# A change to a kernel

A Trainium2 kernel in Tile. Each change is traced through the code before it is run; then its result is given, and at the end why.

## The inputs

From the reference program:

~~~python
D_MODEL = 1024
BATCH = 1
SEQ = 512
DEPTH = 1
N_META = 16
EPS = 1e-6
DA_HEADS = 4
DA_HEAD_DIM = 64
DA_V_DIM = 2 * DA_HEAD_DIM
DA_WIDTH = DA_HEADS * DA_V_DIM
ROPE_THETA = 500000.0
ROPE_DIM = DA_HEAD_DIM // 4
Q_BLOCK = 128
GLA_HEADS = 4
GLA_DK = 64
GLA_DV = 128
GLA_WIDTH = GLA_HEADS * GLA_DV
GLA_GATE_RANK = 16
GLA_TAU = 16.0
GLA_CHUNK = 64
MIX_WIDTH = DA_WIDTH + GLA_WIDTH
IN_SIZES = (DA_HEADS * 2 * DA_HEAD_DIM, DA_HEADS * 2 * DA_HEAD_DIM, DA_WIDTH, GLA_HEADS * GLA_DK, GLA_HEADS * GLA_DK, GLA_WIDTH, GLA_WIDTH, GLA_GATE_RANK, GLA_GATE_RANK)
IN_WIDTH = sum(IN_SIZES)
PEER_HEADS = 8
PEER_NKEYS = 128
PEER_EXPERTS = PEER_NKEYS * PEER_NKEYS
PEER_KEY_DIM = 128
PEER_TOPK = 16
PEER_BLOCK = 256
GRID_W = 64
CTX_LEN = 256
D_FOURIER = 256
FOURIER_GROUPS = 4
D_CONV = 256
CONV_WIDTH = 31
N_NA_HEADS = 8
NA_HEAD_DIM = 64
D_NA = N_NA_HEADS * NA_HEAD_DIM
WIN_ROWS = 8
WIN_COLS = 16
QKV_START = D_FOURIER + 2 * D_CONV
KV_START = QKV_START + D_NA
N_MOD = 6
def setup_inputs(seed=0):
    out = dict(first_inputs(seed))
    for name, value in second_inputs(seed + 1).items():
        if name != "x":
            out[name + "_2"] = value
    return out
def setup_inputs(seed=0):
    import zlib
    import numpy as np
    out = dict(_drawn_inputs(seed))
    spreads = {}
    factors = {'da_subln_w': 3.25,
     'gla_gate_b_f': 2.976,
     'gla_gate_b_b': 3.168,
     'gla_norm_w': 3.85,
     'final_norm_w': 2.989,
     'norm1_g_2': 3.514,
     'conv_dw_b_2': 24.358,
     'conv_norm_g_2': 18.743,
     'conv_norm_b_2': 43.986,
     'conv_pw_b_2': 39.244,
     'na_rpb_2': 8.0,
     'norm2_g_2': 3.369,
     'ln2_w': 2.859}
    for name, (base, spread) in spreads.items():
        noise = np.random.default_rng([zlib.crc32(name.encode()), seed]).standard_normal(out[name].shape)
        drawn = base * np.exp(spread * noise) if base else spread * noise
        out[name] = jnp.asarray(drawn.astype(out[name].dtype))
    for name, factor in factors.items():
        out[name] = (out[name] * factor).astype(out[name].dtype)
    return out
~~~

## The kernel

This version passes the check below. Parts that the changes do not touch are left out, as marked.

~~~python
from contextlib import ExitStack
import numpy as np
import concourse.bass as bass
import concourse.tile as tile
from concourse import mybir
F32 = mybir.dt.float32
F32R = mybir.dt.float32r
BF16 = mybir.dt.bfloat16
I32 = mybir.dt.int32
U32 = mybir.dt.uint32
AF = mybir.ActivationFunctionType
OP = mybir.AluOpType
AX = mybir.AxisListType
PSUM = bass.MemoryType.PSUM
DRAM = bass.MemoryType.DRAM
D = 1024
KT = 8
N = 512
META = 16
T = N + META
EPS = 1e-6
LN_EPS = 1e-5
# ... lines 23 to 27 left out
COFF = {}
_o = 0
for _n, _w in COLS:
    COFF[_n] = (_o, _w)
    _o += _w
NCOL = _o
# ... lines 34 to 48 left out
    dq, dk, dv, gq, gk, gv, gr, zf, zb = np.split(w, np.cumsum([512, 512, 512, 256, 256, 512, 512, 16])[:8], axis=1)
    qk = np.concatenate([np.concatenate([gq[:, h * 64:h * 64 + 64], gk[:, h * 64:h * 64 + 64]], 1) for h in range(4)], 1)
    o['w1t'] = _ktile(np.concatenate([dq, dk, qk, gr], 1), 128)
    o['w1z'] = _ktile(np.concatenate([zf, zb], 1), 32)[0]
    o['w1v'] = np.concatenate([_ktile(dv, 512), _ktile(gv, 512)], 0).reshape(2, 128, 4, 1024).transpose(0, 2, 1, 3).copy()
    g2 = np.zeros((128, 4, 128), np.float32)
# ... lines 55 to 60 left out
    def col(v):
        return v.reshape(-1, 128).T
    gb = np.concatenate([i['gla_gate_b_f'][0].reshape(4, 64).T, i['gla_gate_b_b'][0].reshape(4, 64).T], 0)
    cols = dict(ln1=col(i['ln1_w'][0]), subln=col(i['da_subln_w'][0]), glanorm=col(i['gla_norm_w'][0]), gateb=gb,
                ln2=col(i['ln2_w'][0]), fin1=col(i['final_norm_w']), n1g=col(i['norm1_g_2'][0]),
                n2g=col(i['norm2_g_2'][0]), fin2=col(i['final_norm_g_2']), adab=col(i['ada_b_2'][0]),
                dwb=col(i['conv_dw_b_2'][0]), cng=col(i['conv_norm_g_2'][0]), cnb=col(i['conv_norm_b_2'][0]),
                pwb=col(i['conv_pw_b_2'][0]),
                dw=np.concatenate([i['conv_dw_w_2'][0][:, :128].T, i['conv_dw_w_2'][0][:, 128:].T], 1),
# ... lines 70 to 95 left out
    hf = np.zeros((128, 3), np.float32)
# ... lines 97 to 149 left out
def program(tc, a, dbg=None):
    dbg = dbg or {}
    nc = tc.nc
    V, S, PE, G = nc.vector, nc.scalar, nc.tensor, nc.gpsimd
    top = ExitStack()
    const = top.enter_context(tc.tile_pool(name="const", bufs=1))
    def dump(name, ap):
        if name in dbg:
            nc.sync.dma_start(dbg[name], ap)
    ident = const.tile([128, 128], F32, name="ident")
    nc.sync.dma_start(ident, a['ident'])
    cols = const.tile([128, NCOL], F32, name="cols")
    nc.sync.dma_start(cols, a['cols'])
    ones = const.tile([128, 128], F32, name="ones")
    V.memset(ones, 1.0)
    half = const.tile([128, 3], F32, name="half")
    nc.sync.dma_start(half, a['half'])
    biases = {}
    def cconst(v):
        if v not in biases:
            t = const.tile([128, 1], F32, name=f"c{len(biases)}")
            V.memset(t, v)
            biases[v] = t
        return biases[v]
    def col(name, k=0):
        o = COFF[name][0] + k
        return cols[:, o:o + 1]
    def mm3(out, lhs, rhs, first, last):
        PE.matmul(out, lhs[0], rhs[0], start=first, stop=False)
        PE.matmul(out, lhs[0], rhs[1], start=False, stop=False)
        PE.matmul(out, lhs[1], rhs[0], start=False, stop=last)
# ... lines 181 to 185 left out
    def split(hi, lo, raw):
        S.copy(hi, raw)
        V.tensor_sub(lo, raw, hi.bitcast(F32))
    def wsplit(pool, src, n=1024, bufs=4, tag="w", rbufs=3):
        raw = pool.tile([128, n], F32, name=tag + "raw", bufs=rbufs)
        nc.sync.dma_start(raw, src)
        hi = pool.tile([128, n], F32R, name=tag + "hi", bufs=bufs)
        lo = pool.tile([128, n], F32R, name=tag + "lo", bufs=bufs)
        split(hi, lo, raw)
        return hi, lo
    def rstd_of(pool, ps, n, feat, eps, tag="rs", bufs=1):
        y = pool.tile([128, n], F32, name=tag + "y", bufs=bufs)
        b = pool.tile([128, n], F32, name=tag + "b", bufs=bufs)
        S.activation(y, ps, AF.Ln, bias=cconst(eps), scale=1.0 / feat)
        S.activation(y, y, AF.Exp, scale=-0.5)
        V.tensor_mul(b, y, y)
        V.scalar_tensor_tensor(b, ps, eps * feat, b, op0=OP.add, op1=OP.mult)
        V.tensor_scalar(b, b, -0.5 / feat, 1.5, op0=OP.mult, op1=OP.add)
# ... lines 204 to 217 stand in the diff
    W2 = ap1.tile([128, 4, N], F32, name="W2")
    km = ap1.tile([128, 4, META], F32, name="km")
# ... lines 220 to 258 stand in the diff
                for k in range(KT):
                    w_ = (wh[:, k * 128:k * 128 + 128], wl[:, k * 128:k * 128 + 128])
                    for hf in range(2):
                        sl = slice(hf * 264, hf * 264 + 264)
                        mm3(p[:, hf, :264], w_, (xh[:, k, sl], xl[:, k, sl]), k == 0, k == KT - 1)
            else:
                p = psB()
# ... lines 266 to 275 stand in the diff
                S.activation(w1v[:, 0:264], p[:, 0, :264], AF.Copy, scale=half[:, 2:3])
                S.activation(w1v[:, 264:512], p[:, 1, :248], AF.Copy, scale=half[:, 2:3])
                w2v = W2[:, h]
                V.tensor_copy(w2v[0:64, 0:264], p[64:128, 0, :264])
                V.tensor_copy(w2v[0:64, 264:512], p[64:128, 1, :248])
                V.tensor_copy(km[0:64, h], p[64:128, 1, 248:264])
# ... lines 282 to 287 stand in the diff
            for k in range(KT):
                w_ = (wh[:, k * 32:k * 32 + 32], wl[:, k * 32:k * 32 + 32])
# ... lines 290 to 426 stand in the diff
            for h in range(2):
                p = psB()
                for b in range(4):
# ... lines 430 to 449 stand in the diff
                        for b in range(4):
                            sl = slice(b * 128, b * 128 + 128)
                            PE.matmul(p[:, sl], XK[:, h, sl], X[:, h, sl], start=True, stop=True)
                        p4 = p.rearrange("p (a b) -> p a b", a=4)
# ... lines 454 to 460 left out
                    elif s == 128:
                        p = psB()
                        for j in range(4):
                            i = j ^ 1
                            PE.matmul(p[:, j * 128:j * 128 + 128], XK[:, h, j * 128:j * 128 + 128],
                                      X[:, h, i * 128:i * 128 + 128], start=True, stop=True)
                        for j in range(4):
# ... lines 468 to 487 stand in the diff
            V.tensor_copy(sm[0:64, :, 0:META - 1], LG[0:64, hs, N + 1:T])
            d = 1
            while d < META:
                s2 = gp.tile([128, 2, META], F32, name="sm2", bufs=2)
                V.tensor_copy(s2, sm)
                V.tensor_add(sm[:, :, 0:META - d], s2[:, :, 0:META - d], s2[:, :, d:META])
                d *= 2
            S.activation(sm, sm, AF.Exp, scale=1.0 / 16)
            V.tensor_mul(sm, sm, km[:, hs])
            X = gp.tile([128, 2, N], F32, name="X", bufs=2)
# ... lines 498 to 519 stand in the diff
        PE.matmul(pn, ones, sq, start=k == 0, stop=k == KT - 1)
    hp_ = top.enter_context(tc.tile_pool(name="h", bufs=1, side="right"))
    h1 = hp_.tile([128, KT, N], F32, name="h1")
    hnp = ExitStack()
    hpool = hnp.enter_context(tc.tile_pool(name="hn", bufs=1, side="right"))
# ... lines 525 to 533 stand in the diff
            p = psB()
            for k in range(KT):
# ... lines 536 to 542 stand in the diff
            split(hn[0][:, k], hn[1][:, k], xp[:, k])
        for g in range(2):
            p = psB()
# ... lines 546 to 559 stand in the diff
    gnat = up.tile([128, 128], F32, name="gnat")
    iota = rp.tile([128, 128], F32, name="iota")
    nc.sync.dma_start(iota, a['iota'])
    ts = rp.tile([128, 4, 16, 16], F32, name="ts")
    ti = rp.tile([128, 4, 16, 16], U32, name="ti")
    with ExitStack() as es:
        wp = es.enter_context(tc.tile_pool(name="wq", bufs=1))
        skey = wp.tile([128, 16, 128], F32, name="skey")
        nc.sync.dma_start(skey, a['skey'])
        for j in range(16):
            wh, wl = wsplit(wp, a['peerq'][j], bufs=2)
# ... lines 571 to 591 left out
    def route(nt):
# ... lines 593 to 596 left out
        t1 = ts[:, nt, 1:16:2]
# ... lines 598 to 620 left out
        V.tensor_tensor(ab[1], bits[2], bits[3], op=OP.subtract)
        V.scalar_tensor_tensor(ab[1], bp2, 64.0, ab[1], op0=OP.is_lt, op1=OP.mult)
        V.tensor_tensor(ab[1], ab[1], bits[3], op=OP.add)
# ... lines 624 to 635 left out
        V.tensor_tensor(g, bs, bs[:, :, 0:1].to_broadcast([128, 8, 16]), op=OP.subtract)
        S.activation(g, g, AF.Exp)
        z = rp.tile([128, 8], F32, name="gz")
        V.reduce_sum(z, g, AX.X)
# ... lines 640 to 645 stand in the diff
        for j, t in enumerate((i1, i2, g)):
            PE.transpose(p[:, j * 128:j * 128 + 128], t, ident)
        trt = rp.tile([128, 3, 128], F32, name="trt", bufs=2)
        S.copy(trt, p[:, :384].rearrange("p (a b) -> p a b", a=3))
        neg = rp.tile([128, 2, 128], F32, name="neg", bufs=2)
        S.mul(neg, trt[:, 0:3:2], -1.0)
        for n0 in range(0, 128, 64):
            gs = rp.tile([128, 128, 64], F32, name="gs", bufs=2)
            for n1 in range(0, 64, 8):
                oa = rp.tile([128, 8, 128], F32, name="oa", bufs=2)
                ob = rp.tile([128, 8, 128], F32, name="ob", bufs=3)
                m = n0 + n1
                V.tensor_tensor(oa, iota[:, None, :].to_broadcast([128, 8, 128]),
# ... lines 659 to 665 stand in the diff
                        V.tensor_scalar(ob[:, q], iota, trt[:, 0, n:n + 1], trt[:, 2, n:n + 1], op0=OP.is_equal,
                                        op1=OP.mult)
                for q0 in range(0, 8, 4):
                    p = psR.tile([128, 512], F32, name="pg", bufs=4)
# ... lines 670 to 672 left out
            for q in range(0, 128, 32):
                nc.sync.dma_start(gd[q:q + 32, :, nt * 128 + n0:nt * 128 + n0 + 64].rearrange("a b n -> b a n"),
                                  gs[:, q:q + 32])
    for nt in range(3):
        spread(nt)
    i1, i2, g = route(3)
# ... lines 679 to 685 stand in the diff
    def prep_u(i):
        if i < 128:
            us[i] = wsplit(up, a['ut'][i], bufs=2, tag="u")
    def upass(i):
        wh, wl = us.pop(i)
# ... lines 691 to 706 left out
    vp = pe.enter_context(tc.tile_pool(name="vp", bufs=1))
    po = [[psO.tile([128, 512], F32, name=f"po{n}{d}") for d in range(2)] for n in range(3)]
    def prep_v(i):
# ... lines 710 to 713 left out
        wh, wl = wsplit(vp, a['v'][i * 128:i * 128 + 128], bufs=2, tag="v")
# ... lines 715 to 724 left out
    def vpass(i):
        wh, wl, ch, cl = vs.pop(i)
# ... lines 727 to 735 left out
        r = vp.tile([128, D], F32, name="gr", bufs=3)
        G.indirect_dma_start(r, None, src, bass.IndirectOffsetOnAxis(ap=idx[:, j:j + 1], axis=0))
        return r
    def gather_u(j):
        r = gath(a['u'], j)
        V.tensor_tensor_reduce(out=junk, in0=r, in1=hnat, scale=1.0, scalar=0.0, op0=OP.mult, op1=OP.add,
                               accum_out=aact[:, j:j + 1])
# ... lines 743 to 749 left out
    def gathers():
# ... lines 751 to 755 left out
        for j in range(128):
            gather_v(j)
            yield
    with tc.manual_schedule(engines={nc.vector.engine}):
# ... lines 760 to 772 stand in the diff
            if i >= NG - 1 and i < 127:
                upass(i + 1)
                prep_v(i + 1)
            vpass(i)
        for _ in gth:
            pass
    V.tensor_add(acc[0], acc[0], acc[1])
    for n in range(4):
        if n < 3:
            o = vp.tile([128, D], F32, name="gr", bufs=3)
# ... lines 783 to 786 left out
        for g in range(2):
            p = psU.tile([128, 512], F32, name="pu")
            for k in range(4):
                kk = 4 * g + k
# ... lines 791 to 795 left out
    dump('h2', h1)
    b2 = ExitStack()
    psx = ExitStack()
    ps = psx.enter_context(tc.tile_pool(name="ps2", bufs=1, space=PSUM))
# ... lines 800 to 826 stand in the diff
    V.tensor_add(mod, mod, cols[:, ab:ab + 48])
    V.tensor_add(modc, modc, cols[:, ab:ab + 16])
    scl = cp.tile([128, 3, KT], F32, name="scl")
    for j, (m, g) in enumerate(((mod[:, 8:16], 'n1g'), (modc[:, 8:16], 'n1g'), (mod[:, 32:40], 'n2g'))):
        o = COFF[g][0]
        V.scalar_tensor_tensor(scl[:, j], m, 1.0, cols[:, o:o + 8], op0=OP.add, op1=OP.mult)
    def modulated(pool, src, n, sc_, sh, hi, lo):
        pn = psB()
        for k in range(KT):
            norm_sum(pool, src[:, k], k, pn[:, :n])
        rs = rstd_of(pool, pn[:, :n], n, D, EPS)
# ... lines 838 to 842 left out
    with ExitStack() as es:
        fp = es.enter_context(tc.tile_pool(name="fin1", bufs=1))
        pn = psB()
        for k in range(KT):
            norm_sum(fp, h1[:, k], k, pn)
        rs = rstd_of(fp, pn, N, D, EPS)
# ... lines 849 to 852 left out
    np_ = nst.enter_context(tc.tile_pool(name="na", bufs=1))
    qz = np_.tile([128, 8, N], F32, name="qz")
# ... lines 855 to 865 left out
    with ExitStack() as es:
        lp = es.enter_context(tc.tile_pool(name="lat", bufs=1, side="right"))
        wp = es.enter_context(tc.tile_pool(name="w2", bufs=1, side="right"))
# ... lines 869 to 877 left out
        for j in (4, 5, 6, 7, 8, 9, 10, 11, 2, 3, 0, 1):
# ... lines 879 to 882 left out
            if j < 2:
                pv = p.rearrange("p (c r) -> p r c", r=8)
# ... lines 885 to 898 left out
        ws = [wsplit(wp, a['w2v'][c]) for c in range(4)]
# ... lines 900 to 915 left out
        ws = [wsplit(wp, a['w2u'][c]) for c in range(2)]
# ... lines 917 to 926 left out
    mixp = mp.enter_context(tc.tile_pool(name="mix2", bufs=1, side="right"))
    mix = [mixp.tile([128, KT, N], F32R, name=f"mx{j}") for j in range(2)]
    pc_ = "p (r c) -> p c r"
    with ExitStack() as es:
        vp = es.enter_context(tc.tile_pool(name="conv", bufs=1, side="right"))
# ... lines 932 to 949 left out
        rs = rstd_of(vp, p, N, 256, LN_EPS, tag="cr")
# ... lines 951 to 962 left out
        fp = es.enter_context(tc.tile_pool(name="fou", bufs=1, side="right"))
# ... lines 964 to 988 left out
        ap_ = es.enter_context(tc.tile_pool(name="natt", bufs=1, side="right"))
# ... lines 990 to 993 left out
            bias = ap_.tile([128, 256], F32, name="bias", bufs=4)
# ... lines 995 to 1030 left out
        with tc.tile_pool(name="dbgp", bufs=1) as dbp:
# ... lines 1032 to 1036 left out
        wp = es.enter_context(tc.tile_pool(name="wo2", bufs=1, side="right"))
# ... lines 1038 to 1046 left out
    with ExitStack() as es:
        lp = es.enter_context(tc.tile_pool(name="ml", bufs=1, side="right"))
        with ExitStack() as e2:
            hp2 = e2.enter_context(tc.tile_pool(name="ml1", bufs=1, side="right"))
# ... lines 1051 to 1055 left out
            sq = lp.tile([128, 32, N], F32, name="sq")
# ... lines 1057 to 1122 left out
~~~

## The check

Each version is built for the chip and then run in the instruction-level simulator with its race detector on. The run must end, and the outputs must be finite and agree with the reference within bounds. A version can fail by a data race, a semaphore race, a deadlock, NaN or inf, wrong values, a read of memory that it has not written, or a refusal by the build. The simulator fills memory that was never written with NaN and refuses most reads of bytes that still belong to an earlier tile. Tile gives a tile its slot at its first write; tiles of one tag take their slots in the order in which the code first writes them, while other ready work may be reordered; a deadlock over slots is found when the kernel is built.

## Change 1, to the kernel above

~~~diff
--- before.py
+++ after.py
@@ -204,14 +204,17 @@
         V.tensor_mul(y, y, b)
         return y
     act1 = ExitStack()
-    ap1 = act1.enter_context(tc.tile_pool(name="act1", bufs=1))
-    ps = act1.enter_context(tc.tile_pool(name="ps1", bufs=1, space=PSUM))
+    ap1 = act1.enter_context(tc.tile_pool(name="act1", bufs=1, side="right"))
+    ps1 = ExitStack()
+    ps = ps1.enter_context(tc.tile_pool(name="ps1", bufs=1, space=PSUM))
+    dram = top.enter_context(tc.tile_pool(name="dram", bufs=1, space=DRAM))
+    md = dram.tile([2, 6144], F32, name="md")
     def psA():
         return ps.tile([128, 2, 512], F32, name="psA", bufs=2)
     def psB():
         return ps.tile([128, 512], F32, name="psB", bufs=4)
-    qraw = ap1.tile([128, 4, N], F32, name="qraw")
-    kraw = ap1.tile([128, 4, T], F32, name="kraw")
+    qz = ap1.tile([128, 4, 2, N], F32, name="qz")
+    kr = ap1.tile([128, 4, T], F32, name="kr")
     dv = ap1.tile([128, 5, 512], F32, name="dv")
     gv = ap1.tile([128, 5, 512], F32, name="gv")
     W1 = ap1.tile([128, 4, N], F32, name="W1")
@@ -220,39 +223,115 @@
     gr = ap1.tile([128, 4, N], F32, name="gr")
     LG = ap1.tile([128, 4, T], F32, name="LG")
     lam = ap1.tile([128, 1], F32, name="lam")
-    V.memset(dv[:, 4, :], 0.0)
-    V.memset(gv[:, 4, :], 0.0)
-    V.memset(km, 0.0)
     with ExitStack() as es:
-        xp = es.enter_context(tc.tile_pool(name="xn", bufs=1, side="right"))
-        wp = es.enter_context(tc.tile_pool(name="w1", bufs=2, side="right"))
-        xT = xp.tile([128, KT, T], F32, name="xT")
-        for k in range(0, KT, 2):
-            nc.sync.dma_start(xT[:, k:k + 2], a['xT'][:, k:k + 2])
-        lv = xp.tile([128, 4, 64], F32, name="lv")
-        G.dma_start(lv, bass.AP(tensor=a['lamv'].tensor, offset=a['lamv'].offset, ap=[[0, 128], [64, 4], [1, 64]]))
-        lp = xp.tile([128, 2, 64], F32, name="lp")
-        V.tensor_mul(lp, lv[:, 0:4:2], lv[:, 1:4:2])
-        ls = xp.tile([128, 2], F32, name="ls")
-        V.reduce_sum(ls, lp, AX.X)
-        S.activation(ls, ls, AF.Exp)
-        V.tensor_sub(lam, ls[:, 0:1], ls[:, 1:2])
-        V.tensor_scalar(lam, lam, 0.8 - 0.6, -1.0, op0=OP.add, op1=OP.mult)
-        pn = psA()
-        for k in range(KT):
-            sq = xp.tile([128, T], F32, name="sq", bufs=2)
-            S.activation(sq, xT[:, k], AF.Square)
-            for hf in range(2):
-                PE.matmul(pn[:, hf, :264], ones, sq[:, hf * 264:hf * 264 + 264], start=k == 0, stop=k == KT - 1)
-        rs = rstd_of(xp, pn[:, :, :264], T, D, EPS)
+        xp = es.enter_context(tc.tile_pool(name="xn", bufs=1))
+        wp = es.enter_context(tc.tile_pool(name="w1", bufs=2))
         xh = xp.tile([128, KT, T], F32R, name="xh")
         xl = xp.tile([128, KT, T], F32R, name="xl")
-        for k in range(KT):
-            t = xp.tile([128, T], F32, name="xr", bufs=2)
-            V.scalar_tensor_tensor(t, xT[:, k], col('ln1', k), rs, op0=OP.mult, op1=OP.mult)
-            split(xh[:, k], xl[:, k], t)
+        sil = xp.tile([128, KT, 2], F32, name="sil")
+        def ada_load(j, kk):
+            w = wp.tile([128, 2, 512], F32, name="aw", bufs=4)
+            nc.sync.dma_start(w, a['ada'][j, kk].rearrange("p (a b) -> p a b", a=2))
+            return w
+        def ada_row(j, p, n):
+            r = wp.tile([2, 512], F32, name="ar", bufs=2)
+            S.copy(r[:n], p[:n])
+            nc.sync.dma_start(md[0:n, j * 512:j * 512 + 512], r[:n])
+        with ExitStack() as e2:
+            xq = e2.enter_context(tc.tile_pool(name="x0", bufs=1))
+            xT = xq.tile([128, KT, T], F32, name="xT")
+            for k in range(0, KT, 2):
+                nc.sync.dma_start(xT[:, k:k + 2], a['xT'][:, k:k + 2])
+            for j, n in enumerate(('c', 'cctx')):
+                o = COFF[n][0]
+                S.activation(sil[:, :, j], cols[:, o:o + 8], AF.Silu)
+            V.memset(dv[:, 4, :], 0.0)
+            V.memset(gv[:, 4, :], 0.0)
+            V.memset(km, 0.0)
+            G.memset(qz[64:128, :, 0], 0.0)
+            G.memset(qz[0:64, :, 1], 0.0)
+            lv = xq.tile([128, 4, 64], F32, name="lv")
+            G.dma_start(lv, bass.AP(tensor=a['lamv'].tensor, offset=a['lamv'].offset, ap=[[0, 128], [64, 4], [1, 64]]))
+            lp = xq.tile([128, 2, 64], F32, name="lp")
+            V.tensor_mul(lp, lv[:, 0:4:2], lv[:, 1:4:2])
+            ls = xq.tile([128, 2], F32, name="ls")
+            V.reduce_sum(ls, lp, AX.X)
+            S.activation(ls, ls, AF.Exp)
+            V.tensor_sub(lam, ls[:, 0:1], ls[:, 1:2])
+            V.tensor_scalar(lam, lam, 0.8 - 0.6, -1.0, op0=OP.add, op1=OP.mult)
+            pn = psA()
+            for k in range(KT):
+                sq = xq.tile([128, T], F32, name="sq", bufs=2)
+                S.activation(sq, xT[:, k], AF.Square)
+                for hf in range(2):
+                    PE.matmul(pn[:, hf, :264], ones, sq[:, hf * 264:hf * 264 + 264], start=k == 0, stop=k == KT - 1)
+            for j in range(2):
+                p = psB()
+                for kk in range(4):
+                    w = ada_load(j, kk)
+                    for k2 in range(2):
+                        k = 2 * kk + k2
+                        PE.matmul(p[:2], sil[:, k], w[:, k2], start=k == 0, stop=k == KT - 1)
+                ada_row(j, p, 2)
+            rs = rstd_of(xq, pn[:, :, :264], T, D, EPS)
+            for k in range(KT):
+                t = xq.tile([128, T], F32, name="xr", bufs=2)
+                V.scalar_tensor_tensor(t, xT[:, k], col('ln1', k), rs, op0=OP.mult, op1=OP.mult)
+                split(xh[:, k], xl[:, k], t)
+        sp = es.enter_context(tc.tile_pool(name="s1", bufs=1))
+        rope = sp.tile([128, 2, T], F32, name="rope")
+        nc.sync.dma_start(rope, a['rope'])
+        ropeP = sp.tile([128, 128], F32, name="ropeP")
+        nc.sync.dma_start(ropeP, a['ropeP'])
+        g2 = sp.tile([128, 4, 128], F32, name="g2")
+        nc.sync.dma_start(g2, a['g2'])
+        def ada_steps():
+            for j in range(2, 12):
+                n = 2 if j < 4 else 1
+                accs = [sp.tile([128, 512], F32, name=f"aa{q}", bufs=2) for q in range(n)]
+                for kk in range(4):
+                    w = ada_load(j, kk)
+                    for k2 in range(2):
+                        k = 2 * kk + k2
+                        for q in range(n):
+                            if k == 0:
+                                V.tensor_scalar(accs[q], w[:, k2], sil[:, k, q:q + 1], None, op0=OP.mult)
+                            else:
+                                V.scalar_tensor_tensor(accs[q], w[:, k2], sil[:, k, q:q + 1], accs[q], op0=OP.mult,
+                                                       op1=OP.add)
+                    yield
+                for q in range(n):
+                    p = psB()
+                    PE.matmul(p[:2], ones[:, :2], accs[q], start=True, stop=True)
+                    r = wp.tile([2, 512], F32, name="ar", bufs=2)
+                    S.copy(r[:1], p[:1])
+                    nc.sync.dma_start(md[q:q + 1, j * 512:j * 512 + 512], r[:1])
+        ada = ada_steps()
+        def ada_go(n):
+            for _ in range(n):
+                next(ada, None)
+        def halves(ap):
+            return ap.rearrange("p (a b) -> p a b", a=2)
+        def rotate(raw, j):
+            if j < 4:
+                p = psB()
+                PE.matmul(p, ropeP, raw[:, :N], start=True, stop=True)
+                t1 = sp.tile([128, T], F32, name="t1", bufs=2)
+                V.tensor_mul(t1[:, :N], p, rope[:, 1, :N])
+                V.tensor_mul(raw[:, :N], raw[:, :N], rope[:, 0, :N])
+                V.tensor_add(qz[0:64, j, 0], t1[0:64, :N], raw[0:64, :N])
+                V.tensor_add(qz[64:128, j, 1], t1[64:128, :N], raw[64:128, :N])
+            else:
+                p = psA()
+                for hf in range(2):
+                    PE.matmul(p[:, hf, :264], ropeP, raw[:, hf * 264:hf * 264 + 264], start=True, stop=True)
+                t1 = sp.tile([128, T], F32, name="t1", bufs=2)
+                V.tensor_mul(halves(t1), p[:, :, :264], halves(rope[:, 1]))
+                V.tensor_mul(raw, raw, rope[:, 0])
+                V.tensor_add(kr[:, j - 4], t1, raw)
+        later = []
         def projT(j):
-            wh, wl = wsplit(wp, a['w1t'][j])
+            wh, wl = wsplit(wp, a['w1t'][j], bufs=3)
             full = 4 <= j < 12
             if full:
                 p = psA()
@@ -266,10 +345,16 @@
                 for k in range(KT):
                     w_ = (wh[:, k * 128:k * 128 + 128], wl[:, k * 128:k * 128 + 128])
                     mm3(p, w_, (xh[:, k, :N], xl[:, k, :N]), k == 0, k == KT - 1)
+            while later:
+                later.pop()()
             if j < 4:
-                S.mul(qraw[:, j], p, 0.125)
+                raw = sp.tile([128, T], F32, name="raw", bufs=2)
+                S.mul(raw[:, :N], p, 0.125)
+                later.append(lambda: rotate(raw, j))
             elif j < 8:
-                S.copy(kraw[:, j - 4].rearrange("p (a b) -> p a b", a=2), p[:, :, :264])
+                raw = sp.tile([128, T], F32, name="raw", bufs=2)
+                S.copy(halves(raw), p[:, :, :264])
+                later.append(lambda: rotate(raw, j))
             elif j < 12:
                 h = j - 8
                 w1v = W1[:, h]
@@ -282,6 +367,7 @@
                 V.tensor_copy(w2v[64:128, :], w1v[0:64, :])
             else:
                 S.activation(gr[:, j - 12], p, AF.Silu)
+            ada_go(3)
         def projz():
             wh, wl = wsplit(wp, a['w1z'], 256, tag="wz", bufs=1, rbufs=1)
             p = psA()
@@ -290,137 +376,145 @@
                 for hf in range(2):
                     sl = slice(hf * 264, hf * 264 + 264)
                     mm3(p[:32, hf, :264], w_, (xh[:, k, sl], xl[:, k, sl]), k == 0, k == KT - 1)
-            z = xp.tile([128, T], F32, name="z")
-            V.memset(z, 0.0)
-            S.copy(z[:32].rearrange("p (a b) -> p a b", a=2), p[:32, :, :264])
-            g2 = xp.tile([128, 4, 128], F32, name="g2")
-            nc.sync.dma_start(g2, a['g2'])
-            for h in range(4):
-                p = psA()
-                for hf in range(2):
-                    PE.matmul(p[:, hf, :264], g2[:, h], z[:, hf * 264:hf * 264 + 264], start=True, stop=True)
-                zz = xp.tile([128, T], F32, name="zz", bufs=2)
-                e = xp.tile([128, T], F32, name="ze", bufs=2)
-                S.activation(zz.rearrange("p (a b) -> p a b", a=2), p[:, :, :264], AF.Identity, bias=col('gateb', h))
-                S.activation(e, zz, AF.Abs)
-                S.activation(e, e, AF.Exp, scale=-1.0)
-                S.activation(e, e, AF.Ln, bias=cconst(1.0))
-                V.scalar_tensor_tensor(LG[:, h], zz, 0.0, e, op0=OP.min, op1=OP.subtract)
+            z = sp.tile([128, T], F32, name="z")
+            G.memset(z, 0.0)
+            S.copy(halves(z[:32]), p[:32, :, :264])
+            def gates():
+                e = sp.tile([128, 4, T], F32, name="ze")
+                for h in range(4):
+                    p = psA()
+                    for hf in range(2):
+                        PE.matmul(p[:, hf, :264], g2[:, h], z[:, hf * 264:hf * 264 + 264], start=True, stop=True)
+                    S.activation(halves(LG[:, h]), p[:, :, :264], AF.Identity, bias=col('gateb', h))
+                    S.activation(e[:, h], LG[:, h], AF.Abs)
+                    S.activation(e[:, h], e[:, h], AF.Exp, scale=-1.0)
+                for h in range(4):
+                    S.activation(e[:, h], e[:, h], AF.Ln, bias=cconst(1.0))
+                    V.scalar_tensor_tensor(LG[:, h], LG[:, h], 0.0, e[:, h], op0=OP.min, op1=OP.subtract)
+            later.append(gates)
         def projV(j, dst):
-            ws = [wsplit(wp, a['w1v'][j, c]) for c in range(4)]
+            pp = [psB() for _ in range(4)] + [psA()[:, 0]]
+            for c in range(4):
+                wh, wl = wsplit(wp, a['w1v'][j, c], bufs=3)
+                for t in range(5):
+                    m = 128 if t < 4 else META
+                    tl = slice(t * 128, t * 128 + m)
+                    for k in (2 * c, 2 * c + 1):
+                        o = (k % 2) * 512
+                        mm3(pp[t][:m], (xh[:, k, tl], xl[:, k, tl]), (wh[:, o:o + 512], wl[:, o:o + 512]), k == 0,
+                            k == KT - 1)
+                ada_go(2)
             for t in range(5):
                 m = 128 if t < 4 else META
-                p = psB()
-                for k in range(KT):
-                    wh, wl = ws[k // 2]
-                    o = (k % 2) * 512
-                    tl = slice(t * 128, t * 128 + m)
-                    mm3(p[:m], (xh[:, k, tl], xl[:, k, tl]), (wh[:, o:o + 512], wl[:, o:o + 512]), k == 0, k == KT - 1)
-                S.copy(dst[:m, t], p[:m])
+                S.copy(dst[:m, t], pp[t][:m])
+        projz()
+        for j in range(8, 12):
+            projT(j)
+        projV(1, gv)
         for j in range(8):
             projT(j)
         projV(0, dv)
-        projz()
-        for j in range(8, 16):
+        for j in range(12, 16):
             projT(j)
-        projV(1, gv)
-    dump('qraw', qraw)
-    dump('kraw', kraw)
-    dump('dv', dv)
-    dump('LG', LG)
-    mixp = act1.enter_context(tc.tile_pool(name="mix", bufs=1))
-    mix = [mixp.tile([128, KT, N], F32R, name=f"mix{j}") for j in range(2)]
-    def headnorm(pool, p, wcol, extra, hi_dst, lo_dst):
-        sq = pool.tile([128, N], F32, name="hsq", bufs=2)
-        S.activation(sq, p, AF.Square)
-        pn = psB()
-        PE.matmul(pn, ones, sq, start=True, stop=True)
-        r = rstd_of(pool, pn, N, 128, EPS, tag="hr", bufs=2)
-        t = pool.tile([128, N], F32, name="ht", bufs=2)
-        pv = "p (r c) -> p c r"
-        V.scalar_tensor_tensor(t.rearrange("p (c r) -> p c r", r=8), p.rearrange(pv, r=8), wcol,
-                               r.rearrange(pv, r=8), op0=OP.mult, op1=OP.mult)
-        if extra is not None:
-            V.tensor_mul(t.rearrange("p (c r) -> p c r", r=8), t.rearrange("p (c r) -> p c r", r=8),
-                         extra.rearrange(pv, r=8))
-        split(hi_dst, lo_dst, t)
+        ada_go(999)
+    mrp = ExitStack()
+    mixr = mrp.enter_context(tc.tile_pool(name="mixr", bufs=1)).tile([128, KT, N], F32, name="mixr")
     with ExitStack() as es:
+        hn_ = es.enter_context(tc.tile_pool(name="hno", bufs=1, side="right"))
+        def headnorm(o, wcol, gates, dst):
+            sq = hn_.tile([128, 2, N], F32, name="hsq")
+            S.activation(sq, o, AF.Square)
+            pn = psA()
+            for h in range(2):
+                PE.matmul(pn[:, h], ones, sq[:, h], start=True, stop=True)
+            r = rstd_of(hn_, pn.rearrange("p a b -> p (a b)"), 2 * N, 128, EPS, tag="hr").rearrange("p (a b) -> p a b", a=2)
+            pv = "p h (r c) -> p h c r"
+            d = dst.rearrange("p h (c r) -> p h c r", r=8)
+            for h in range(2):
+                V.scalar_tensor_tensor(d[:, h], o.rearrange(pv, r=8)[:, h], wcol, r.rearrange(pv, r=8)[:, h], op0=OP.mult,
+                                       op1=OP.mult)
+                if gates is not None:
+                    V.tensor_mul(d[:, h], d[:, h], gates.rearrange(pv, r=8)[:, h])
         dp = es.enter_context(tc.tile_pool(name="da", bufs=1, side="right"))
-        rope = dp.tile([128, 2, T], F32, name="rope")
-        nc.sync.dma_start(rope, a['rope'])
-        ropeP = dp.tile([128, 128], F32, name="ropeP")
-        nc.sync.dma_start(ropeP, a['ropeP'])
         subw = dp.tile([128, 1], F32, name="subw")
         V.tensor_scalar(subw, col('subln'), 1.0 - (0.8 - 0.6), None, op0=OP.mult)
-        for h in range(4):
-            p = psB()
-            PE.matmul(p, ropeP, qraw[:, h], start=True, stop=True)
-            t1 = dp.tile([128, T], F32, name="t1", bufs=2)
-            t2 = dp.tile([128, T], F32, name="t2", bufs=2)
-            V.tensor_mul(t1[:, :N], p, rope[:, 1, :N])
-            V.tensor_mul(t2[:, :N], qraw[:, h], rope[:, 0, :N])
-            qz = dp.tile([128, 2, N], F32, name="qz", bufs=2)
-            V.memset(qz[64:128, 0], 0.0)
-            V.memset(qz[0:64, 1], 0.0)
-            V.tensor_add(qz[0:64, 0], t1[0:64, :N], t2[0:64, :N])
-            V.tensor_add(qz[64:128, 1], t1[64:128, :N], t2[64:128, :N])
-            p = psA()
-            for hf in range(2):
-                PE.matmul(p[:, hf, :264], ropeP, kraw[:, h, hf * 264:hf * 264 + 264], start=True, stop=True)
-            t1 = dp.tile([128, T], F32, name="t1", bufs=2)
-            t2 = dp.tile([128, T], F32, name="t2", bufs=2)
-            kr = dp.tile([128, T], F32, name="kr", bufs=2)
-            V.tensor_mul(t1.rearrange("p (a b) -> p a b", a=2), p[:, :, :264], rope[:, 1].rearrange("p (a b) -> p a b", a=2))
-            V.tensor_mul(t2, kraw[:, h], rope[:, 0])
-            V.tensor_add(kr, t1, t2)
-            aT = dp.tile([128, 5, N], F32, name="aT", bufs=1)
-            V.memset(aT[:, 4], 0.0)
-            for nt in range(4):
-                Z = dp.tile([128, 2], F32, name="Z", bufs=4)
-                nm = dp.tile([128, 2], F32, name="nm", bufs=4)
-                pc = []
-                for c in range(2):
-                    p = psA()
-                    for hf in range(2):
-                        PE.matmul(p[:, hf, :264], qz[:, c, nt * 128:nt * 128 + 128], kr[:, hf * 264:hf * 264 + 264],
-                                  start=True, stop=True)
-                    V.reduce_max(nm[:, c:c + 1], p[:, :, :264], AX.XY, negate=True)
-                    e = dp.tile([128, T], F32, name=f"e{c}", bufs=2)
-                    S.activation(e.rearrange("p (a b) -> p a b", a=2), p[:, :, :264], AF.Exp, bias=nm[:, c:c + 1],
-                                 accum_out=Z[:, c:c + 1])
-                    pc.append(e)
-                r = dp.tile([128, 2], F32, name="rZ", bufs=4)
-                V.reciprocal(r, Z)
-                V.tensor_mul(r[:, 1:2], r[:, 1:2], lam)
-                V.tensor_scalar(pc[0], pc[0], r[:, 0:1], None, op0=OP.mult)
-                V.scalar_tensor_tensor(pc[0], pc[1], r[:, 1:2], pc[0], op0=OP.mult, op1=OP.add)
-                pt = psB()
-                for kb in range(4):
-                    PE.transpose(pt[:, kb * 128:kb * 128 + 128], pc[0][:, kb * 128:kb * 128 + 128], ident)
-                S.copy(aT[:, 0:4, nt * 128:nt * 128 + 128], pt.rearrange("p (a b) -> p a b", a=4))
-                pt = psB()
-                PE.transpose(pt[:META, :128], pc[0][:, N:T], ident)
-                S.copy(aT[:META, 4, nt * 128:nt * 128 + 128], pt[:META, :128])
+        aTm = [dp.tile([128, N], F32, name=f"aTm{j}") for j in range(2)]
+        for t in aTm:
+            G.memset(t, 0.0)
+        ds = {}
+        def da_scores(i):
+            h, nt = divmod(i, 4)
+            Z = dp.tile([128, 2], F32, name="Z", bufs=4)
+            nm = dp.tile([128, 2], F32, name="nm", bufs=4)
+            pc = []
+            for c in range(2):
+                p = psA()
+                for hf in range(2):
+                    PE.matmul(p[:, hf, :264], qz[:, h, c, nt * 128:nt * 128 + 128], kr[:, h, hf * 264:hf * 264 + 264],
+                              start=True, stop=True)
+                V.reduce_max(nm[:, c:c + 1], p[:, :, :264], AX.XY, negate=True)
+                e = dp.tile([128, T], F32, name=f"e{c}", bufs=2)
+                S.activation(e.rearrange("p (a b) -> p a b", a=2), p[:, :, :264], AF.Exp, bias=nm[:, c:c + 1],
+                             accum_out=Z[:, c:c + 1])
+                pc.append(e)
+            r = dp.tile([128, 2], F32, name="rZ", bufs=4)
+            V.reciprocal(r, Z)
+            V.tensor_mul(r[:, 1:2], r[:, 1:2], lam)
+            S.activation(pc[0], pc[0], AF.Copy, scale=r[:, 0:1])
+            V.scalar_tensor_tensor(pc[0], pc[1], r[:, 1:2], pc[0], op0=OP.mult, op1=OP.add)
+            ds[i] = pc[0]
+        def da_turn(i):
+            h, nt = divmod(i, 4)
+            e = ds.pop(i)
+            if nt == 0:
+                ds['a'] = dp.tile([128, 4, N], F32, name="aT")
+                ds['m'] = psB()
+            pt = psB()
+            for kb in range(4):
+                PE.transpose(pt[:, kb * 128:kb * 128 + 128], e[:, kb * 128:kb * 128 + 128], ident)
+            PE.transpose(ds['m'][:META, nt * 128:nt * 128 + 128], e[:, N:T], ident)
+            S.copy(ds['a'][:, :, nt * 128:nt * 128 + 128], pt.rearrange("p (a b) -> p a b", a=4))
+            if nt == 3:
+                S.copy(aTm[h % 2][:META], ds['m'][:META])
+        def da_out(i):
+            h, nt = divmod(i, 4)
+            if nt < 3:
+                return
             p = psB()
             for kb in range(5):
-                PE.matmul(p, dv[:, kb, h * 128:h * 128 + 128], aT[:, kb], start=kb == 0, stop=kb == 4)
-            headnorm(dp, p, subw, None, mix[0][:, h], mix[1][:, h])
-    with ExitStack() as es:
+                rhs = ds['a'][:, kb] if kb < 4 else aTm[h % 2]
+                PE.matmul(p, dv[:, kb, h * 128:h * 128 + 128], rhs, start=kb == 0, stop=kb == 4)
+            if h % 2 == 0:
+                ds['o'] = hn_.tile([128, 2, N], F32, name="ho")
+            S.copy(ds['o'][:, h % 2], p)
+            if h % 2:
+                headnorm(ds['o'], subw, None, mixr[:, h - 1:h + 1])
+        def da_all():
+            for t in range(16 + 2):
+                if t < 16:
+                    da_scores(t)
+                if 0 <= t - 1 < 16:
+                    da_turn(t - 1)
+                if 0 <= t - 2:
+                    da_out(t - 2)
+                yield
         gp = es.enter_context(tc.tile_pool(name="gla", bufs=1, side="right"))
         sib = gp.tile([128, 6, 128], F32, name="sib")
         nc.sync.dma_start(sib, a['sib'])
-        for hp in range(2):
+        ATm = [gp.tile([128, 2, N], F32, name="ATm")]
+        G.memset(ATm[0], 0.0)
+        def gla_all():
+            for hp in range(2):
+                yield from gla_pair(hp)
+        def gla_pair(hp):
             hs = slice(2 * hp, 2 * hp + 2)
             P = gp.tile([128, 2, N], F32, name="P")
             Q = gp.tile([128, 2, N], F32, name="Q")
             V.tensor_copy(P[0:64], LG[0:64, hs, :N])
-            V.memset(P[64:128], 0.0)
+            G.memset(P[64:128], 0.0)
             V.tensor_copy(Q[64:128], LG[64:128, hs, :N])
-            V.memset(Q[0:64], 0.0)
-            tot = LG[:, hs, :N]
+            G.memset(Q[0:64], 0.0)
             AT = gp.tile([128, 2, 4, N], F32, name="AT", bufs=1)
-            ATm = gp.tile([128, 2, N], F32, name="ATm", bufs=1)
-            V.memset(ATm, 0.0)
             def diag(h):
                 full = AT[:, h]
                 return bass.AP(tensor=full.tensor, offset=full.offset, ap=[full.ap[0], [N + 128, 4], [1, 128]])
@@ -430,20 +524,10 @@
                     sl = slice(b * 128, b * 128 + 128)
                     PE.matmul(p[:, sl], W2[:, 2 * hp + h, sl], W1[:, 2 * hp + h, sl], start=True, stop=True)
                 S.copy(diag(h), p.rearrange("p (a b) -> p a b", a=4))
-            s = 1
-            while s <= 256:
-                nb = N // (2 * s)
-                def eo(ap, par):
-                    return ap.rearrange("p h (n t s) -> p h n t s", t=2, s=s)[:, :, :, par]
-                X = gp.tile([128, 2, N], F32, name="X", bufs=2)
-                XK = gp.tile([128, 2, N], F32, name="XK", bufs=2)
-                E = gp.tile([128, 2, N], F32, name="E", bufs=2)
-                S.activation(eo(E, 1), eo(P, 1), AF.Exp, scale=1.0 / 16)
-                S.activation(eo(E, 0), eo(Q, 0), AF.Exp, scale=1.0 / 16)
-                V.tensor_mul(eo(X, 1), eo(E, 1), eo(W1[:, hs], 1))
-                V.tensor_mul(eo(X, 0), eo(E, 0), eo(W2[:, hs], 0))
-                S.activation(eo(XK, 0), eo(X, 0), AF.Copy, scale=half[:, 0:1])
-                S.activation(eo(XK, 1), eo(X, 1), AF.Copy, scale=half[:, 1:2])
+            yield
+            def eo(ap, par, s):
+                return ap.rearrange("p h (n t s) -> p h n t s", t=2, s=s)[:, :, :, par]
+            def products(s, X, XK):
                 for h in range(2):
                     if s <= 64:
                         p = psB()
@@ -468,20 +552,39 @@
                             i = j ^ 1
                             S.copy(AT[:, h, j, i * 128:i * 128 + 128], p[:, j * 128:j * 128 + 128])
                     else:
-                        p = psA()
-                        for j in range(4):
-                            o = 256 if j < 2 else 0
-                            PE.matmul(p[:, j // 2, (j % 2) * 256:(j % 2) * 256 + 256], XK[:, h, j * 128:j * 128 + 128],
-                                      X[:, h, o:o + 256], start=True, stop=True)
-                        S.copy(AT[:, h, 0:2, 256:512], p[:, 0].rearrange("p (a b) -> p a b", a=2))
-                        S.copy(AT[:, h, 2:4, 0:256], p[:, 1].rearrange("p (a b) -> p a b", a=2))
+                        for g in range(2):
+                            p = psB()
+                            o = 256 if g == 0 else 0
+                            for j in range(2):
+                                jj = 2 * g + j
+                                PE.matmul(p[:, j * 256:j * 256 + 256], XK[:, h, jj * 128:jj * 128 + 128],
+                                          X[:, h, o:o + 256], start=True, stop=True)
+                            S.copy(AT[:, h, 2 * g:2 * g + 2, o:o + 256], p.rearrange("p (a b) -> p a b", a=2))
+            tot = LG[:, hs, :N]
+            prev = None
+            s = 1
+            while s <= 256:
+                nb = N // (2 * s)
+                X = gp.tile([128, 2, N], F32, name="X", bufs=2)
+                XK = gp.tile([128, 2, N], F32, name="XK", bufs=2)
+                E = gp.tile([128, 2, N], F32, name="E", bufs=2)
+                S.activation(eo(E, 1, s), eo(P, 1, s), AF.Exp, scale=1.0 / 16)
+                S.activation(eo(E, 0, s), eo(Q, 0, s), AF.Exp, scale=1.0 / 16)
+                V.tensor_mul(eo(X, 1, s), eo(E, 1, s), eo(W1[:, hs], 1, s))
+                V.tensor_mul(eo(X, 0, s), eo(E, 0, s), eo(W2[:, hs], 0, s))
+                S.activation(eo(XK, 0, s), eo(X, 0, s), AF.Copy, scale=half[:, 0:1])
+                S.activation(eo(XK, 1, s), eo(X, 1, s), AF.Copy, scale=half[:, 1:2])
                 t4 = tot.rearrange("p h (n t) -> p h n t", t=2)
-                V.tensor_add(eo(P, 1), eo(P, 1), t4[:, :, :, 0, None].to_broadcast([128, 2, nb, s]))
+                V.tensor_add(eo(P, 1, s), eo(P, 1, s), t4[:, :, :, 0, None].to_broadcast([128, 2, nb, s]))
                 if s < 256:
-                    V.tensor_add(eo(Q, 0), eo(Q, 0), t4[:, :, :, 1, None].to_broadcast([128, 2, nb, s]))
+                    V.tensor_add(eo(Q, 0, s), eo(Q, 0, s), t4[:, :, :, 1, None].to_broadcast([128, 2, nb, s]))
                     nt_ = gp.tile([128, 2, nb], F32, name=f"tot{s}")
                     V.tensor_add(nt_, t4[:, :, :, 0], t4[:, :, :, 1])
                     tot = nt_
+                if prev is not None:
+                    products(*prev)
+                prev = (s, X, XK)
+                yield
                 s *= 2
             sm = gp.tile([128, 2, META], F32, name="sm")
             V.memset(sm, 0.0)
@@ -498,22 +601,35 @@
             E = gp.tile([128, 2, N], F32, name="E", bufs=2)
             S.activation(E, P, AF.Exp, scale=1.0 / 16)
             V.tensor_mul(X, E, W1[:, hs])
+            products(*prev)
+            yield
             for h in range(2):
                 p = psB()
                 PE.matmul(p[:META], sm[:, h], X[:, h], start=True, stop=True)
-                S.copy(ATm[:META, h], p[:META])
+                S.copy(ATm[0][:META, h], p[:META])
+            yield
+            o = hn_.tile([128, 2, N], F32, name="ho")
             for h in range(2):
                 p = psB()
                 hh = 2 * hp + h
                 for kb in range(5):
-                    rhs = AT[:, h, kb] if kb < 4 else ATm[:, h]
+                    rhs = AT[:, h, kb] if kb < 4 else ATm[0][:, h]
                     PE.matmul(p, gv[:, kb, hh * 128:hh * 128 + 128], rhs, start=kb == 0, stop=kb == 4)
-                headnorm(gp, p, col('glanorm'), gr[:, hh], mix[0][:, 4 + hh], mix[1][:, 4 + hh])
-    if 'mix' in dbg:
-        with tc.tile_pool(name="dbgp", bufs=1) as dbp:
-            m = dbp.tile([128, KT, N], F32, name="m")
-            V.tensor_add(m, mix[0].bitcast(F32), mix[1].bitcast(F32))
-            dump('mix', m)
+                S.copy(o[:, h], p)
+            headnorm(o, col('glanorm'), gr[:, hs], mixr[:, 4 + 2 * hp:6 + 2 * hp])
+            yield
+        da, gla = da_all(), gla_all()
+        nd, ng = 18, 26
+        for t in range(ng):
+            next(gla, None)
+            while nd and (18 - nd) * ng < 18 * (t + 1):
+                next(da, None)
+                nd -= 1
+        for g in (da, gla):
+            for _ in g:
+                pass
+    act1.close()
+    dump('mixr', mixr)
     def norm_sum(pool, src, k, pn, tag="nsq"):
         sq = pool.tile([128, src.shape[-1]], F32, name=tag, bufs=2)
         S.activation(sq, src, AF.Square)
@@ -525,9 +641,12 @@
     hn = [hpool.tile([128, KT, N], F32R, name=f"hn{j}") for j in range(2)]
     hnat = hpool.tile([128, D], F32, name="hnat")
     with ExitStack() as es:
-        wp = es.enter_context(tc.tile_pool(name="wo", bufs=1, side="right"))
+        wp = es.enter_context(tc.tile_pool(name="wo", bufs=1))
+        mix = [wp.tile([128, KT, N], F32R, name=f"mix{j}") for j in range(2)]
         xp = wp.tile([128, KT, N], F32, name="xp")
         nc.sync.dma_start(xp, a['xTp'])
+        for k in range(KT):
+            split(mix[0][:, k], mix[1][:, k], mixr[:, k])
         pn = psB()
         for d in range(KT):
             wh, wl = wsplit(wp, a['wout'][d], bufs=2)
@@ -536,7 +655,9 @@
                 w_ = (wh[:, k * 128:k * 128 + 128], wl[:, k * 128:k * 128 + 128])
                 mm3(p, w_, (mix[0][:, k], mix[1][:, k]), k == 0, k == KT - 1)
             V.tensor_add(h1[:, d], p, xp[:, d])
-            norm_sum(wp, h1[:, d], d, pn)
+            if d:
+                norm_sum(wp, h1[:, d - 1], d - 1, pn)
+        norm_sum(wp, h1[:, KT - 1], KT - 1, pn)
         rs = rstd_of(wp, pn, N, D, EPS)
         for k in range(KT):
             V.scalar_tensor_tensor(xp[:, k], h1[:, k], col('ln2', k), rs, op0=OP.mult, op1=OP.mult)
@@ -546,14 +667,14 @@
             for k in range(4):
                 PE.transpose(p[:, k * 128:k * 128 + 128], xp[:, 4 * g + k, ND:], ident)
             S.copy(hnat[:, g * 512:g * 512 + 512], p)
-    act1.close()
+    mrp.close()
+    ps1.close()
     dump('h1', h1)
     pe = ExitStack()
     psU = pe.enter_context(tc.tile_pool(name="psU", bufs=2, space=PSUM))
     rt = ExitStack()
     psR = rt.enter_context(tc.tile_pool(name="psR", bufs=1, space=PSUM))
     up = pe.enter_context(tc.tile_pool(name="up", bufs=1))
-    dram = pe.enter_context(tc.tile_pool(name="dram", bufs=1, space=DRAM))
     gd = dram.tile([128, 128, ND], F32, name="gd")
     rp = rt.enter_context(tc.tile_pool(name="rp", bufs=1))
     idx = up.tile([128, 128], I32, name="idx")
@@ -640,6 +761,7 @@
         V.reciprocal(z, z)
         V.tensor_tensor(g, g, z[:, :, None].to_broadcast([128, 8, 16]), op=OP.mult)
         return res[0], res[1], g.rearrange("p a b -> p (a b)")
+    ACTB = (1, 4, 6)
     def spread(nt):
         i1, i2, g = route(nt)
         p = psR.tile([128, 512], F32, name="pg", bufs=4)
@@ -659,7 +781,7 @@
                                 trt[:, 1, m:m + 8, None].to_broadcast([128, 8, 128]), op=OP.is_equal)
                 for q in range(8):
                     n = m + q
-                    if n1 % 16:
+                    if (n1 // 8) % 8 in ACTB:
                         S.activation(ob[:, q], iota, AF.Abs, bias=neg[:, 0, n:n + 1])
                         S.activation(ob[:, q], ob[:, q], AF.Relu, scale=neg[:, 1, n:n + 1], bias=trt[:, 2, n:n + 1])
                     else:
@@ -679,7 +801,7 @@
     V.tensor_copy(gnat, g)
     V.scalar_tensor_tensor(i1, i1, 128.0, i2, op0=OP.mult, op1=OP.add)
     V.tensor_copy(idx, i1)
-    NG = 36
+    NG = 48
     ges = {}
     sd = dram.tile([NG, 128, ND], F32, name="sd")
     us, vs = {}, {}
@@ -760,13 +882,14 @@
         gth = gathers()
         prep_v(0)
         done, cost = 0, 0
-        total = (128 - NG) * 2 + NG
+        WV = 0.5
+        total = (128 - NG) * 2 + NG * WV
         for i in range(128):
             if i + 2 < 128 and i + 2 >= NG:
                 prep_u(i + 2)
             if i + 1 < NG:
                 prep_v(i + 1)
-            cost += 2 if i >= NG else 1
+            cost += 2 if i >= NG else WV
             while done < 256 * cost // total:
                 next(gth, None)
                 done += 1
@@ -800,27 +923,8 @@
     def psB():
         return ps.tile([128, 512], F32, name="psB", bufs=8)
     cp = b2.enter_context(tc.tile_pool(name="cond", bufs=1))
-    dram = b2.enter_context(tc.tile_pool(name="dram2", bufs=1, space=DRAM))
-    md = dram.tile([2, 6144], F32, name="md")
-    sil = cp.tile([128, KT, 2], F32, name="sil")
-    for j, n in enumerate(('c', 'cctx')):
-        o = COFF[n][0]
-        S.activation(sil[:, :, j], cols[:, o:o + 8], AF.Silu)
     mod = cp.tile([128, 48], F32, name="mod")
     modc = cp.tile([128, 16], F32, name="modc")
-    with ExitStack() as es:
-        wp = es.enter_context(tc.tile_pool(name="ada", bufs=1))
-        for j in range(12):
-            p = psB()
-            for kk in range(4):
-                w = wp.tile([128, 2, 512], F32, name="aw", bufs=4)
-                nc.sync.dma_start(w, a['ada'][j, kk].rearrange("p (a b) -> p a b", a=2))
-                for k2 in range(2):
-                    k = 2 * kk + k2
-                    PE.matmul(p[:2], sil[:, k], w[:, k2], start=k == 0, stop=k == KT - 1)
-            r = wp.tile([2, 512], F32, name="ar", bufs=2)
-            S.copy(r, p[:2])
-            nc.sync.dma_start(md[:, j * 512:j * 512 + 512], r)
     nc.sync.dma_start(mod, md[0].rearrange("(k p) -> p k", p=128))
     nc.sync.dma_start(modc, md[1, :2048].rearrange("(k p) -> p k", p=128))
     ab = COFF['adab'][0]
~~~

### Trace

**Step 1. The diff, hunk by hunk.**
- Setup: pool `act1` moves to the right side. `ps1` gets its own stack. `dram` and `md` open at the top. `qz` and `kr` replace `qraw` and `kraw`.
- Front phase: pools `xn`, `w1`, `x0`, `s1` on the left. The ada rows move here, partly as a generator, with tags `aw`, `ar`, `aa0`, `aa1`.
- `projT`, `projz`: deferred closures in `later`. `projV` holds four `psB` tiles and one `psA`.
- Attention: `hno` (`hsq`, `hry`, `hrb`, `ho`), `da`, `gla`. Two generators are interleaved, and their output goes to `mixr`.
- GLA products are delayed by one level; s = 256 uses `psB`.
- Output projection: `mix` is split in `wo`; `norm_sum` lags by one; closes are moved.
- Routing: `ACTB`; `NG` is 48; `WV` is 0.5.
- Second block: the ada code is removed; reads of `md` stay.

**Step 2. Does the front phase fit SBUF?**
- `act1`: 16384 + 8448 + 10240 + 10240 + 8192 + 8192 + 256 + 8192 + 8448 = 78592, plus `lam`.
- `xn`: 33792 + 64.
- `w1`: `aw` 16384, `ar` 4096, three `w` tags of 12288 each, `wz` 3072, giving 60416.
- `s1`: 4224 + 512 + 2048 + 8192 + 4224 + 4224 + 2112 + 8448 = 33984.

The sum is 206848. The printed constants `ident` and `ones` add 1024. `cols` has an unprinted width, probably under 1 KiB. Against about 208 KiB about 4 KiB remain, so no overflow is shown.

**Step 3. Do the deferred closures bind the right values?** `later.append(lambda: rotate(raw, j))` captures the locals of one `projT` call, and neither name is rebound there. `projT(7)` leaves its closure across `projV(0, dv)`; `projT(12)` runs it through `while later`. `gates` is popped by `projT(8)`. All are drained. In `rotate`, the two `qz` halves that are not added into are zeroed by the `G.memset` pair, so all of `qz` has a writer.

**Step 4. Can `projV` lock the ada generator?** `pp` takes all four `psB` slots at c = 0. An ada `psB` tile reached by `ada_go(2)` must wait for a release. The remaining `projV` matmuls need only weights and slots already held, so they are ready work and may run ahead. The copies to `dst` then free the banks. No cycle here.

**Step 5. Is `md` complete?** Columns j = 0, 1 come from `ada_row(j, p, 2)`. For j = 2, 3 both rows are written; for j = 4 to 11 only row 0 is. The reads are `md[0]` and `md[1, :2048]`, which match. `ada_go(999)` drains the generator. `ones[:, :2]` sums over partitions, and row 0 of the result is the one copied.

**Step 6. The interleave, run by hand.** A GLA pair yields once after the diagonal, nine times for s = 1 to 256, then after `products(*prev)`, after `ATm`, and after `headnorm`: 13 yields. Call 13, at t = 12, runs pair 0's `o = hn_.tile([128, 2, N], F32, name="ho")` and its `headnorm`.

Attention steps follow `(18 - nd) * ng < 18 * (t + 1)`. At t = 0: 0 < 18, then 26 < 18 is false, so one step runs. By the end of t = 11 the bound is 216. 8 × 26 = 208 passes and 9 × 26 = 234 does not, so nine steps, 0 to 8, have run. Step 5 ran `da_out(3)`, which is h = 0, nt = 3. It made `ds['o']` under tag `ho` and copied half 0 into it. Head 1's half comes with `da_out(7)` in step 9. At t = 12 the bound is 234, and 234 < 234 is false, so step 9 runs only at t = 13.

**Step 7. Can two `ho` tiles wait on each other?** `hno` has `bufs=1` and `ho` names no count, so there is one slot. In code order:
1. DA `ho`, first written in `da_out(3)`.
2. GLA pair 0 `ho`, written by `S.copy(o[:, h], p)`.
3. GLA `hsq`, written by `S.activation(sq, o, AF.Square)`.
4. DA second half, then DA `hsq`, in `da_out(7)`.

GLA's `ho` cannot get the slot until DA's `ho` is released. That release needs the reads in DA's `headnorm`, starting with its `hsq` activation. Could that run early as ready work? `hsq` is also one tag with one slot, and tiles of a tag are first written in code order, so GLA's `hsq` must be written first. GLA's `hsq` reads GLA's `ho`. The circle is DA `ho` release → DA `hsq` → GLA `hsq` → GLA `ho` → DA `ho` release. Nothing outside it frees a slot. `hry` and `hrb` have one slot each and repeat the pattern. It does not depend on timing.

**Step 8. Does PSUM offer a way out?** GLA's two `p` tiles sit in `psB` awaiting their copies to `ho`, leaving two banks for DA. `da_turn(8)` and `da_out(7)` can proceed that far, filling `ds['o'][:, 1]`. Progress then stops at `hsq`. Spare PSUM does not help.

**Step 9. Which `aT` does `da_out` read?** In step 5, `da_turn(4)` comes before `da_out(3)`. `da_turn(4)` has nt = 0 and sets `ds['a']` to a new tile, writing columns 0 to 127 only. `da_out(3)` then reads `ds['a'][:, kb]` over all 512 columns. Columns 128 to 511 are unwritten in that tile and hold head 0's data. This is a second fault, but one the simulator would meet, after the build.

**Step 10. Remaining places.** Relative to `act1` the pools nest: `es` closes before `act1.close()`, and `wo` before `mrp.close()`. For `WV`, the cost ends at 24 + 160 = 184, equal to `total`, so the gather count reaches 256. `upass` for i below `NG` is in left-out lines. The `ACTB` choice only moves work between two existing branches. `split` of `mixr` into `mix` writes every k before the matmuls.

**Step 11. Weighing.** Two faults stand. The slot circle over `ho` and `hsq` follows from code order and single buffers, and is found while the kernel is built. The early rebinding of `ds['a']` would be a stale read in the simulator, which is reached only after a build. The forecast is a deadlock at build.

Verdict before the run: it deadlocks (chance of passing: 3 in 100).

### Result

The version deadlocked.

~~~text
DeadlockException: Deadlock detected!
Tile ho_2227 (needed by I-2234, InstTensorCopy from kernel.py::618) is waiting for a slot of tag 'ho' (without tag= or offset=, a tile's tag is its name) of pool 'hno' (bufs=1); all of that tag's slots are held by ho_2048.
Tile X_2418 (needed by I-2423, InstTensorTensor from kernel.py::573) is waiting for a slot of tag 'X' (without tag= or offset=, a tile's tag is its name) of pool 'gla' (bufs=2); all of that tag's slots are held by X_2328, X_2367.
Tile E_2497 (needed by I-2498, InstActivation from kernel.py::571) is waiting for a slot of tag 'E' (without tag= or offset=, a tile's tag is its name) of pool 'gla' (bufs=2); all of that tag's slots are held by E_2420, E_2445.
If the tiles on a line above must be live at the same time, raise bufs= for their tag or give some of them another tag.
  line 1220, in kernel: with tile.TileContext(nc) as tc:
~~~

## Trying a fix

Step 7 found this: `ho_2227` is GLA pair 0's output, first written by I-2234 at line 618, and `ho_2048` is attention's half-filled tile. The X and E waits are later GLA tiles queued behind it. Step 9's `aT` rebinding is mended as well.

~~~diff
--- before.py
+++ after.py
@@ -486,5 +486,5 @@
                 PE.matmul(p, dv[:, kb, h * 128:h * 128 + 128], rhs, start=kb == 0, stop=kb == 4)
             if h % 2 == 0:
-                ds['o'] = hn_.tile([128, 2, N], F32, name="ho")
+                ds['o'] = hn_.tile([128, 2, N], F32, name="hod")
             S.copy(ds['o'][:, h % 2], p)
             if h % 2:
@@ -494,8 +494,8 @@
                 if t < 16:
                     da_scores(t)
+                if 0 <= t - 2:
+                    da_out(t - 2)
                 if 0 <= t - 1 < 16:
                     da_turn(t - 1)
-                if 0 <= t - 2:
-                    da_out(t - 2)
                 yield
         gp = es.enter_context(tc.tile_pool(name="gla", bufs=1, side="right"))
~~~

With its own tag, attention's pair tile no longer blocks GLA's `ho`, and each `headnorm` uses `hsq`, `hry` and `hrb` wholly before the next. The tag adds 4096 bytes; the printed tiles of this phase leave well over that. Running `da_out(3)` before `da_turn(4)` makes it read head 0's `aT` and keeps one slot enough. Left-out lines inside `products` and around `NG` remain the main risk. Chance of passing: 82 in 100.

The patched version passed the check.

The run confirms the patch as a whole; neither hunk was tested alone, and it was not run on a chip. It cures the slot circle for 4096 bytes. With one `aT` slot, a new head's first `S.copy` waits for the earlier head's `da_out` matmuls. "half-filled tile": the message shows only that `ho_2048` holds the slot; by step 8 half 1 could be filled too.

## Why change 1 failed

The rule is code order within a tag: a tile gets its slot at its first write, so with one slot each tile of the tag waits for the release of the one before. A circle closes where that release needs a tile of a second such tag, while an earlier tile of that second tag needs the very tile that waits.

Before the change the attention heads came first and the GLA pairs after them. Each `headnorm` took its tags from its own pool, `dp` or `gp`, and read `p` directly, so no output tile stayed live across the other's work.

On a chip. The build stops while the instructions are being ordered, so no program exists and nothing reaches a chip.

On a chip. The build stops while the instructions are being ordered, so no program exists and nothing reaches a chip.

The trace in hindsight. The forecast was right, and by the real cause: steps 6 and 7 decided it. The recount agrees: 13 yields per pair, nine attention steps by the end of t = 11, and 234 < 234 false at t = 12.

Step 9's early rebinding of `ds['a']` stands in the code, but the failing version never ran, so no run showed it. The patched version calls `da_out` before `da_turn`, so that each head's `aT` is read before the name is bound anew.

To carry over. When two generators are interleaved and draw from one tag whose slots can all be held at once, as with a single-buffered one, list that tag's tiles in code order. Then check whether an earlier tile's last read needs a second shared tag that the waiting user must write first.
